# A change to a kernel

A Trainium2 kernel in raw Bass. Each change is traced through the code before it is run; then its result is given, and at the end why.

## The inputs

From the reference program:

~~~python
D_MODEL = 1024
BATCH = 1
SEQ = 512
DEPTH = 2
EXPAND = 2
E_WIDTH = EXPAND * D_MODEL
CONV_W = 3
CHUNK = 128
SG_HEADS = 8
SG_HEAD_DIM = E_WIDTH // SG_HEADS
N_MIXERS = 2
N_A = (DEPTH + 1) // 2
N_B = DEPTH // 2
EPS = 1e-6
kernel_name = "hybrid_shortconv_gmlp_adaln_encoder"
_drawn_inputs = setup_inputs
def setup_inputs(seed: int = 0) -> dict:
    key = jax.random.key(seed)
    ks = jax.random.split(key, 16)
    f32 = jnp.float32
    D, E = D_MODEL, E_WIDTH
    x = jax.random.normal(ks[0], (BATCH, SEQ, D), f32)
    c = jax.random.normal(ks[1], (BATCH, D), f32)
    norm_g = 1.0 + 0.05 * jax.random.normal(ks[2], (DEPTH, D), f32)
    w_mod = 0.2 * D ** -0.5 * jax.random.normal(ks[3], (DEPTH, D, 3 * D), f32)
    b_mod = 0.02 * jax.random.normal(ks[4], (DEPTH, 3 * D), f32)
    a_w_in = D ** -0.5 * jax.random.normal(ks[5], (N_A, D, 4 * E), f32)
    a_w_conv = CONV_W ** -0.5 * jax.random.normal(ks[6], (N_A, E, CONV_W), f32)
    a_w_out = E ** -0.5 * jax.random.normal(ks[7], (N_A, E, D), f32)
    b_w_in = D ** -0.5 * jax.random.normal(ks[8], (N_B, D, 3 * E), f32)
    b_ln_g = 1.0 + 0.05 * jax.random.normal(ks[9], (N_B, E), f32)
    b_ln_b = 0.02 * jax.random.normal(ks[10], (N_B, E), f32)
    b_w_s = CHUNK ** -0.5 * jax.random.normal(ks[11], (N_B, SG_HEADS, CHUNK, CHUNK), f32)
    b_b_s = 1.0 + 0.1 * jax.random.normal(ks[12], (N_B, SG_HEADS, CHUNK), f32)
    b_w_out = E ** -0.5 * jax.random.normal(ks[13], (N_B, E, D), f32)
    final_g = 1.0 + 0.05 * jax.random.normal(ks[14], (D,), f32)
    return {"x": x, "c": c, "norm_g": norm_g, "w_mod": w_mod, "b_mod": b_mod,
            "a_w_in": a_w_in, "a_w_conv": a_w_conv, "a_w_out": a_w_out,
            "b_w_in": b_w_in, "b_ln_g": b_ln_g, "b_ln_b": b_ln_b,
            "b_w_s": b_w_s, "b_b_s": b_b_s, "b_w_out": b_w_out,
            "final_g": final_g}
def setup_inputs(seed=0):
    import zlib
    import numpy as np
    out = dict(_drawn_inputs(seed))
    spreads = {}
    factors = {'norm_g': 5.288, 'b_mod': 3.064, 'b_ln_g': 45.952, 'b_ln_b': 189.746, 'b_b_s': 23.921}
    for name, (base, spread) in spreads.items():
        noise = np.random.default_rng([zlib.crc32(name.encode()), seed]).standard_normal(out[name].shape)
        drawn = base * np.exp(spread * noise) if base else spread * noise
        out[name] = __import__('jax').numpy.asarray(drawn.astype(out[name].dtype))
    for name, factor in factors.items():
        out[name] = (out[name] * factor).astype(out[name].dtype)
    return out
~~~

## The kernel

This version passes the check below. Parts that the changes do not touch are left out, as marked.

~~~python
from contextlib import ExitStack
import numpy as np
import concourse.bass as bass
from concourse import mybir
F32 = mybir.dt.float32
F32R = mybir.dt.float32r
ACT = mybir.ActivationFunctionType
ALU = mybir.AluOpType
P = 128
D = 1024
S = 512
E = 2048
KD = D // P
KE = E // P
NCH = S // P
HALF = S // 2
EPS = 1e-6
SLOT = 1024
RING = 4
N_RSQRT = 6
X_STEPS = KD + 2 + 1
SQUARES = KD + 2
SQ_STEPS = 1 + 6 + 2
SQ_START = 5
DIRECT = (3, 5)
FREE = 2
WARM = (15, 3, 12)
WARM_END = 8
LEAD = 3
PAIRS = KE // 2
DPAIRS = KD // 2
W_AOUT = 8 * PAIRS
W_BV = W_AOUT + 4 * DPAIRS
W_BUZ = W_BV + 16
W_BOUT = W_BUZ + 4 * PAIRS
W_END = W_BOUT + 4 * DPAIRS
Q_END = 4 * DPAIRS + 4 * PAIRS + W_END
Q_MINUS_W = Q_END - W_END
START_ORDER = (["s0"] * 4 + [0] + ["s1"] * 4 + [2, 1] + ["s2"] * 4 + [3] + ["s3"] * 4
               + [5, 4, "m0", 6, "m1", 7, "m2", "m3", 8, 9, 10])
S_AT = [[q for q, what in enumerate(START_ORDER) if what == f"s{kp}"] for kp in range(4)]
CUT_ORDER = [what for what in START_ORDER if not isinstance(what, str)]
Q_START = len(START_ORDER)
A_ORDER = ["m0", 0, 1, "m1", 2, 3, "m2", 4, "m3", 5, 6, 7]
A_MOD_AT = [A_ORDER.index(f"m{k}") for k in range(4)]
A_W_AT = [A_ORDER.index(k) for k in range(8)]
A_Q0 = Q_START - len(A_ORDER)
C_NORM = 0
C_BMOD = C_NORM + 2 * KD
C_C = C_BMOD + 6 * KD
C_LNG = C_C + KD
C_LNB = C_LNG + KE
C_FG = C_LNB + KE
C_CONV = C_FG + KD
N_COL = C_CONV + 3 * KE
def build(nc, stream, xt, cols_d, wst_d, bs_d, out):
    ctx = ExitStack()
    with ctx:
        def sb(name, shape, dt=F32):
            return ctx.enter_context(nc.sbuf_tensor(name, shape, dt))
        def sem(name):
            return ctx.enter_context(nc.semaphore(name))
        raw = sb("raw", [P, RING, SLOT])
        w_hi = sb("w_hi", [P, RING, SLOT], F32R)
        w_lo = sb("w_lo", [P, RING, SLOT], F32R)
        x = sb("x", [P, KD, S])
        h_hi = sb("h_hi", [P, KD, S], F32R)
# ... lines 68 to 72 left out
        vn_lo = sb("vn_lo", [P, 2, S], F32R)
        rs_bc = sb("rs_bc", [P, 8 * P])
        bs_bc = sb("bs_bc", [P, 8 * P])
        tmp = sb("tmp", [P, 4, S])
        work = sb("work", [P, 2, S])
        ssum = sb("ssum", [P, S])
        term = sb("term", [P, 2, P])
        acc = sb("acc", [P, 2, S])
        cols = sb("cols", [P, N_COL])
        silu_c = sb("silu_c", [P, KD])
        mod = sb("mod", [P, 6 * KD])
        amp = sb("amp", [P, 2 * KD])
        variance = sb("variance", [P, NCH])
        rstd = sb("rstd", [P, NCH])
        ln_rstd = sb("ln_rstd", [P, NCH])
        bstat = sb("bstat", [P, NCH, 4, 6])
        mv = sb("mv", [P, NCH, 2])
        ident = sb("ident", [P, P])
        minus_half = sb("minus_half", [P, NCH])
        ones = sb("ones", [P, P])
        ones_r = sb("ones_r", [P, P], F32R)
        pp = [ctx.enter_context(nc.psum_tensor(f"pp{b}", [P, S], F32)) for b in range(4)]
        p_aux = ctx.enter_context(nc.psum_tensor("p_aux", [P, 4, S], F32))
        p_small, p_rstd = p_aux[:, 0, :], p_aux[:, 1, :]
        p_pair = [p_aux[:, 2 + u, :] for u in range(2)]
        landed = [sem(f"landed{j}") for j in range(RING)]
        consumed = sem("consumed")
        hi_cut = sem("hi_cut")
        blocks = sem("blocks")
        cols_in, x_in, ws_in, bs_in = sem("cols_in"), [sem(f"x_in{k}") for k in range(4)], sem("ws_in"), sem("bs_in")
        consts = sem("consts")
        sc_ready = sem("sc_ready")
        acc_used = sem("acc_used")
        ws_hi_cut, ws_cut = sem("ws_hi_cut"), sem("ws_cut")
        rs_summed = sem("rs_summed")
        sq_ready = sem("sq_ready")
        sq_odd = sem("sq_odd")
        direct_done = sem("direct_done")
        sq_added = sem("sq_added")
        stat_sum, var_ready, power_ready = sem("stat_sum"), sem("var_ready"), sem("power_ready")
        half_done = sem("half_done")
        diag_ready, rstd_bc = sem("diag_ready"), sem("rstd_bc")
        rstd_copied = sem("rstd_copied")
        amp_ready = sem("amp_ready")
        h_scaled = sem("h_scaled")
        h_made, h_hi_cut, h_cut = sem("h_made"), sem("h_hi_cut"), sem("h_cut")
        cg_ready, xh_used, sz_ready, bg_used = sem("cg_ready"), sem("xh_used"), sem("sz_ready"), sem("bg_used")
        y_cut = sem("y_cut")
        x_updated = sem("x_updated")
        v_gelu, v_cut = sem("v_gelu"), sem("v_cut")
        u_gelu = sem("u_gelu")
        vn_cut, sv_done, sv_used = sem("vn_cut"), sem("sv_done"), sem("sv_used")
        z_silu = sem("z_silu")
        out_ready, out_sent = sem("out_ready"), sem("out_sent")
        dve_step = sem("dve_step")
        def q_round(q):
            return 16 * (q // RING + 1)
        ALL = slice(0, S)
        halves = [slice(0, HALF), slice(HALF, S)]
        def x_squared(k):
            return tmp[:, k, :] if k < 4 else (rs_bc, bs_bc)[k // 2 - 2][:, S * (k % 2):S * (k % 2 + 1)]
        def last_bank(layer, half):
            return 2 * ((layer + 1 + half) % 2)
        def v_bank(st):
            return pp[(st + 2) % 4]
        p_half = [p_rstd, p_pair[0]]
        free_at_start = {"act": [sz_ready, u_gelu, z_silu], "pe": [sv_done, blocks],
                         "dve": [bg_used, y_cut, x_updated, v_cut]}
        block = ctx.enter_context(nc.Block())
        @block.sync
        def _(sp):
            sp.dma_start(cols[:, :], cols_d[:, :]).then_inc(cols_in, 16)
            for k in range(4):
                sp.dma_start(x[:, 2 * k:2 * k + 2, :], xt[:, 2 * k:2 * k + 2, :]).then_inc(x_in[k], 16)
            for q in range(RING):
                sp.dma_start(raw[:, q, :], stream[q, :, :]).then_inc(landed[q], 16)
            with sp.Fori(1, Q_END // RING) as r:
                for j in range(RING):
                    sp.wait_ge(consumed, RING * r + (j - RING + 1))
                    sp.dma_start(raw[:, j, :], stream[RING * r + j, :, :]).then_inc(landed[j], 16)
            for n in range(KD):
                half, k = n // DPAIRS, 2 * (n % DPAIRS)
                sp.wait_ge(out_ready, 2 * n + 2)
                at = slice(HALF * half, HALF * (half + 1))
                sp.dma_start(out[:, k:k + 2, at], x[:, k:k + 2, at]).then_inc(out_sent, 16)
            sp.wait_ge(out_sent, 16 * KD)
        @block.gpsimd
        def _(pool):
            pool.memset(ident[:, :], 0.0).then_inc(consts, 1)
            pool.memset(ones[:, :], 1.0).then_inc(consts, 1)
            pool.wait_ge(consts, 2)
            pool.affine_select(out=ident[:, :], in_=ident[:, :], compare_op=ALU.not_equal, fill=1.0, base=0,
                               pattern=[[-1, P]], channel_multiplier=1).then_inc(consts, 1)
            pool.memset(minus_half[:, :], -0.5).then_inc(consts, 1)
            pool.wait_ge(consts, 4)
            for n, k in enumerate((3, 5)):
                pool.wait_ge(sq_ready, k + 1)
                if n:
                    pool.wait_ge(sq_odd, n)
                pool.tensor_tensor(work[:, 0, :], work[:, 0, :] if n else x_squared(1), x_squared(k),
                                   ALU.add).then_inc(sq_odd, 1)
            for k in range(N_RSQRT):
                pool.wait_ge(var_ready, k + 1)
                pool.tensor_tensor(rstd[:, :], variance[:, :], minus_half[:, :], ALU.pow).then_inc(power_ready, 1)
                if k == 0:
                    pool.wait_ge(rstd_copied, 1)
                    for kp in range(1, DPAIRS + 2):
                        if kp > 1:
                            kt = 2 * kp - 3
                            pool.wait_ge(h_hi_cut, kt + 1)
                            pool.wait_ge(h_cut, kt)
                            pool.tensor_tensor(h_lo[:, kt, :], tmp[:, kt % 4, :], h_hi[:, kt, :].bitcast(F32),
                                               ALU.subtract).then_inc(h_cut, 1)
                        for kt in (2 * kp, 2 * kp + 1):
                            if kt < KD:
                                if kt >= 4:
                                    pool.wait_ge(h_cut, kt - 3)
                                pool.tensor_tensor(tmp[:, kt % 4, :], x[:, kt, :], work[:, 1, :],
                                                   ALU.mult).then_inc(h_scaled, 1)
                if k in (0, 2):
                    pool.wait_ge(stat_sum, k + 1)
                    pool.memset(ssum[:, :], 0.0).then_inc(sq_added, 1)
        @block.scalar
        def _(act):
            for s in free_at_start["act"]:
                act.sem_inc(s, FREE)
            def cut_hi(w, slot, land, first=False):
                act.wait_ge(landed[slot[1]], land)
                if not first:
                    act.wait_ge(blocks, 2 * w - (2 * LEAD - FREE))
                act.activation(w_hi[:, slot[0], :], raw[:, slot[1], :], ACT.Copy).then_inc(hi_cut, 1)
            def cut_hi_start(w):
                q = START_ORDER.index(w)
                cut_hi(w, (w % 4, q % 4), q_round(q), first=w < LEAD)
            def cut_hi_late(n, s):
                w = s + LEAD
                cut_hi(4 * n + w, (w % 4, w % 4), 16 * (n + Q_MINUS_W // 4 + w // 4 + 1))
            def h_tiles(layer, done, tiles, at):
                for k in tiles:
                    act.wait_ge(h_scaled, done + k + 1)
                    act.activation(tmp[:, k % 4, at], tmp[:, k % 4, at], ACT.Identity,
                                   scale=amp[:, KD * layer + k:KD * layer + k + 1],
                                   bias=mod[:, 3 * KD * layer + k:3 * KD * layer + k + 1]).then_inc(h_made, 1)
                    act.wait_ge(h_made, done + k + 1)
                    act.activation(h_hi[:, k, at], tmp[:, k % 4, at], ACT.Copy).then_inc(h_hi_cut, 1)
            act.wait_ge(cols_in, 16)
            act.activation(silu_c[:, :], cols[:, C_C:C_C + KD], ACT.Silu).then_inc(sc_ready, 1)
            for k in range(KD):
                act.wait_ge(x_in[k // 2], 16)
                act.activation(x_squared(k), x[:, k, :], ACT.Square).then_inc(sq_ready, 1)
            for kp, before, after in ((0, [0], [2]), (1, [1], []), (2, [3], [5]), (3, [4], [6])):
                if kp == 0:
                    act.wait_ge(consts, 3)
                    act.wait_ge(power_ready, 1)
                    act.wait_ge(sq_added, SQ_START)
                    for st in range(2):
                        ins = act.activation(work[:, 0, P * st:P * (st + 1)], ident[:, :], ACT.Copy,
                                             scale=rstd[:, st:st + 1])
                    ins.then_inc(diag_ready, 1)
                    cut_hi_start(0)
                    act.wait_ge(h_scaled, 2)
                    act.activation(work[:, 1, :], p_rstd[:, :], ACT.Copy).then_inc(rstd_copied, 1)
                if kp:
                    for w in before:
                        cut_hi_start(w)
                act.wait_ge(amp_ready, kp + 1)
                h_tiles(0, 0, (2 * kp, 2 * kp + 1), ALL)
                for w in after:
                    cut_hi_start(w)
            act.dma_start(rs_bc[:, :], wst_d[:, :]).then_inc(ws_in, 16)
            act.dma_start(bs_bc[:, :], bs_d[:, :]).then_inc(bs_in, 16)
            for u in range(2):
                act.wait_ge(blocks, FREE + 9)
                act.wait_ge(h_cut, KD)
                act.activation(tmp[:, 2 + u, :], pp[u][:, :], ACT.Copy).then_inc(cg_ready, 1)
            cut_hi_start(7)
            cut_hi_start(8)
            for u in range(2):
                act.wait_ge(blocks, FREE + 10 + u + 1)
                act.activation(tmp[:, u, :], p_pair[u][:, :], ACT.Silu).then_inc(sz_ready, 1)
            cut_hi_start(9)
            cut_hi_start(10)
            with act.Fori(1, PAIRS) as i:
                for s in range(8):
                    q = A_Q0 + A_W_AT[s]
                    cut_hi(8 * i + (s + LEAD), ((s + LEAD) % 4, q % 4), 48 * i + q_round(q))
                    if s == 2:
                        act.wait_ge(y_cut, 2 * i + FREE)
                        for u in range(2):
                            act.wait_ge(blocks, 16 * i + (FREE + 2 + u + 1))
                            act.activation(tmp[:, 2 + u, :], pp[u][:, :], ACT.Copy).then_inc(cg_ready, 1)
                    if s == 6:
                        for u in range(2):
                            act.wait_ge(blocks, 16 * i + (FREE + 10 + u + 1))
                            act.activation(tmp[:, u, :], pp[u][:, :], ACT.Silu).then_inc(sz_ready, 1)
            def square_x(layer, j):
                for u in range(2):
                    act.wait_ge(x_updated, 2 * j + (X_STEPS * layer + FREE + u + 2))
                    act.wait_ge(sq_added, 2 * j + (SQ_START + SQ_STEPS * layer + 1))
                    act.activation(tmp[:, 2 + u, :], x[:, bass.ds(2 * j + u, 1), :], ACT.Square).then_inc(sq_ready, 1)
            def square_half(layer, half):
                for u in range(2):
                    act.wait_ge(x_updated, X_STEPS * layer + FREE + 1 + 6 + 2 * half + u + 1)
                    if half == 1:
                        act.wait_ge(stat_sum, 2 * layer + 2)
                    act.activation(work[:, 1, HALF * u:HALF * (u + 1)], x[:, 6 + u, halves[half]],
                                   ACT.Square).then_inc(sq_ready, 1)
            act.wait_ge(ws_in, 16)
            act.activation(ws[:, :, 0, :], rs_bc[:, :].rearrange("q (h p) -> q h p", p=P),
                           ACT.Copy).then_inc(ws_hi_cut, 1)
            act.wait_ge(consts, 3)
            act.activation(ones_r[:, :], ones[:, :], ACT.Copy).then_inc(ws_hi_cut, 1)
            with act.Fori(0, DPAIRS - 1) as j:
                for s in range(4):
                    cut_hi_late(j + W_AOUT // 4, s)
                square_x(0, j)
            act.wait_ge(rs_summed, 1)
            for n in range(2):
                act.activation(rs_bc[:, n * S:(n + 1) * S], p_pair[n][:, :], ACT.Copy).then_inc(sv_used, 1)
            last = W_AOUT // 4 + DPAIRS - 1
            cut_hi_late(last, 0)
            square_half(0, 0)
            cut_hi_late(last, 1)
            cut_hi_late(last, 2)
            h_tiles(1, KD, [0, 1], halves[0])
            cut_hi_late(last, 3)
            h_tiles(1, KD, [2, 3, 4], halves[0])
            square_half(0, 1)
            h_tiles(1, KD, [5], halves[0])
            cut_hi_late(W_BV // 4, 0)
            h_tiles(1, KD, [6, 7], halves[0])
            h_tiles(1, 2 * KD, range(6), halves[1])
            cut_hi_late(W_BV // 4, 1)
            h_tiles(1, 2 * KD, [6, 7], halves[1])
            def v_gelus(c, sts, wait):
                for st in sts:
                    act.wait_ge(*wait(st))
                    act.activation(tmp[:, st, :], v_bank(st)[:, :], ACT.Gelu).then_inc(v_gelu, 1)
            act.wait_ge(h_cut, 3 * KD)
            v_gelus(0, (0, 1), lambda st: (half_done, 4))
            for s in range(2, 4):
                cut_hi_late(W_BV // 4, s)
            v_gelus(0, (2, 3), lambda st: (blocks, FREE + 2 * W_BV + 6 + st - 1))
            with act.Fori(1, 4) as c:
                for s in range(4):
                    cut_hi_late(c + W_BV // 4, s)
                act.wait_ge(v_cut, 4 * c + FREE)
                v_gelus(c, range(NCH), lambda st: (blocks, 8 * c + (FREE + 2 * W_BV + 6 + st // 2 + 1)))
            with act.Fori(0, PAIRS) as i:
                for s in range(4):
                    cut_hi_late(i + W_BUZ // 4, s)
# ... lines 324 to 329 left out
                for u in range(2):
                    act.wait_ge(blocks, 8 * i + (FREE + 2 * W_BUZ + 6 + u + 1))
                    act.activation(tmp[:, u, :], pp[u][:, :], ACT.Silu).then_inc(z_silu, 1)
            with act.Fori(0, DPAIRS - 1) as j:
                for s in range(4):
                    cut_hi_late(j + W_BOUT // 4, s)
# ... lines 336 to 340 left out
        def _(pe):
            for s in free_at_start["pe"]:
                pe.sem_inc(s, FREE)
            def unit(out, stationary, rhs_hi, rhs_lo, kts, first, last):
                for n, kt in enumerate(kts):
                    hi, lo = stationary(n)
                    pe.matmul(out, hi, rhs_hi(kt), start=first and n == 0, stop=False)
                    pe.matmul(out, hi, rhs_lo(kt), start=False, stop=False)
                    mm = pe.matmul(out, lo, rhs_hi(kt), start=False, stop=last and n == len(kts) - 1)
                return mm
            def weights(ring, u, width=256):
                return lambda n: tuple(a[:, ring, width * n + P * u:width * n + P * (u + 1)] for a in (w_hi, w_lo))
            def rows(a, at=ALL):
                return lambda kt: a[:, kt, at]
            def keep_clock(n):
                for _ in range(n):
                    pe.matmul(pp[3][:, 0:P], ones[:, :], ones[:, :], start=True, stop=True)
            def mod_columns(pairs, used, begun=False):
                pe.wait_ge(consumed, used)
                for col, parts in pairs:
                    for n, part in enumerate(parts):
                        mm = pe.matmul(p_small[:, col:col + 1], part, ones[:, 0:1], start=n == 0 and not begun,
                                       stop=n == len(parts) - 1, skip_group_check=begun)
                mm.then_inc(acc_used, 1)
            def group_columns(n, used):
                mod_columns([(2 * n + t, [acc[:, n, P * t:P * (t + 1)]]) for t in range(2)], used)
            def half_sums(layer, half):
                pe.wait_ge(sq_added, SQ_START + SQ_STEPS * layer + 1 + 6 + half + 1)
                for st in range(2):
                    pe.matmul(p_half[half][:, st:st + 1], ssum[:, HALF * half + P * st:HALF * half + P * (st + 1)],
                              ones[:, 0:1], start=st == 0, stop=False, skip_group_check=True)
                pe.wait_ge(sq_ready, KD + SQUARES * layer + 6 + 2 * half + 2)
                for st in range(2):
                    mm = pe.matmul(p_half[half][:, st:st + 1], work[:, 1, HALF + P * st:HALF + P * (st + 1)],
                                   ones[:, 0:1], start=False, stop=True, skip_group_check=True)
                mm.then_inc(stat_sum, 1)
            def broadcast(out, n, at):
                pe.wait_ge(diag_ready, n)
                pe.matmul(out, ones[:, :], work[:, 0, at], start=True, stop=True).then_inc(rstd_bc, 1)
            def start_columns(kp):
                mod_columns([(4 * kp + t, [acc[:, kp % 2, P * t:P * (t + 1)]]) for t in range(4)], S_AT[kp][3] + 1,
                            begun=kp == 0)
            def direct_columns():
                for n, kt in enumerate(DIRECT):
                    q = S_AT[0][kt // 2]
                    pe.wait_ge(landed[q % 4], q_round(q))
                    for t in range(4):
                        at = S * (kt % 2) + P * t
                        mm = pe.matmul(p_small[:, t:t + 1], raw[:, q % 4, at:at + P], silu_c[:, kt:kt + 1],
                                       start=n == 0 and t == 0, stop=False, skip_group_check=True)
                    mm.then_inc(direct_done, 1)
# ... lines 392 to 404 left out
            for kp in range(4):
                w = (0, 1, 3, 4)[kp]
                pe.wait_ge(consumed, START_ORDER.index(w) + 1)
                def part(b, u, n, stationary, moving, start, stop):
                    at = slice(S * n + P * (2 * b + u), S * n + P * (2 * b + u + 1))
                    return pe.matmul(pp[2 * b + u][:, :], stationary[:, w % 4, at], moving[:, 2 * kp + n, :],
                                     start=start, stop=stop)
                for n in range(2):
                    k = 2 * kp + n
                    if k == 0:
                        pe.wait_ge(h_hi_cut, 1)
                        for s in (w_hi, w_lo):
                            for b in range(2):
                                for u in range(2):
                                    part(b, u, n, s, h_hi, s is w_hi, False)
                    pe.wait_ge(h_cut, k + 1)
                    for b in range(2):
                        for u in range(2):
                            if k:
                                part(b, u, n, w_hi, h_hi, False, False)
                                part(b, u, n, w_lo, h_hi, False, False)
                            mm = part(b, u, n, w_hi, h_lo, False, k == KD - 1)
                        if n == 1:
# ... lines 428 to 430 left out
                w = (2, 5)[kp // 2]
                pe.wait_ge(consumed, START_ORDER.index(w) + 1)
                for u in range(2):
                    for n in range(2):
                        k = 2 * kp + n
                        at = slice(256 * (k % 4) + P * u, 256 * (k % 4) + P * (u + 1))
                        mm = unit(p_pair[u][:, :], lambda _: (w_hi[:, w % 4, at], w_lo[:, w % 4, at]),
                                  rows(h_hi), rows(h_lo), (k,), k == 0, k == KD - 1)
                    if kp % 2:
                        mm.then_inc(blocks, 1)
            pe.wait_ge(xh_used, 2)
            for w in (6, 7):
                pe.wait_ge(consumed, START_ORDER.index(w) + 1)
                for u in range(2):
                    unit(pp[2 + u][:, :], weights(w % 4, u), rows(h_hi), rows(h_lo), range(4 * (w - 6), 4 * (w - 5)),
# ... lines 446 to 448 left out
            pe.wait_ge(sz_ready, 2 + FREE)
            with pe.Fori(1, PAIRS) as i:
                for s in range(8):
                    q = A_Q0 - 12 + A_W_AT[s + 8 - LEAD] if s < LEAD else A_Q0 + A_W_AT[s - LEAD]
                    pe.wait_ge(consumed, 12 * i + (q + 1))
                    if s == 0:
                        pe.wait_ge(sz_ready, 2 * i + FREE)
# ... lines 456 to 464 left out
                    if s in (4, 6):
                        n = s // 2 - 2
                        group_columns(n, 12 * i + (A_Q0 + A_MOD_AT[2 * n + 1] + 1))
            def out_slot(layer, w0, j, s):
                pe.wait_ge(consumed, 4 * j + (w0 + s + Q_MINUS_W + 1))
                pe.wait_ge(y_cut, KE * layer + 4 * (s + 1) + FREE)
            def out_product(layer, w0, j):
                for s in range(4):
                    out_slot(layer, w0, j, s)
                    for u in range(2):
                        if s == 0:
                            pe.wait_ge(x_updated, 2 * j + (X_STEPS * layer + FREE + u))
                        unit(pp[2 * layer + u][:, :], weights(s, u), rows(y_hi), rows(y_lo),
                             range(4 * s, 4 * s + 4), s == 0, s == 3).then_inc(blocks, 1)
# ... lines 479 to 495 left out
            pe.wait_ge(sz_ready, KE + FREE)
            with pe.Fori(0, DPAIRS - 1) as j:
                out_product(0, W_AOUT, j)
            pe.wait_ge(ws_cut, 1)
# ... lines 500 to 507 left out
            def v_tile(st, s, n):
                kt = 2 * s + n
                left_hi, left_lo = (a[:, kt, P * st:P * (st + 1)] for a in (h_hi, h_lo))
                right_hi, right_lo = (a[:, s, S * n:S * (n + 1)] for a in (w_hi, w_lo))
                pe.matmul(v_bank(st)[:, :], left_hi, right_hi, start=kt == 0, stop=False)
                pe.matmul(v_bank(st)[:, :], left_hi, right_lo, start=False, stop=False)
                return pe.matmul(v_bank(st)[:, :], left_lo, right_hi, start=False, stop=kt == KD - 1)
            for half in range(2):
# ... lines 516 to 519 left out
                for s in range(4):
                    pe.wait_ge(consumed, W_BV + s + Q_MINUS_W + 1)
                    for n in range(2):
                        pe.wait_ge(h_cut, KD * (1 + half) + 2 * s + n + 1)
# ... lines 524 to 532 left out
                if half == 0:
                    mm.then_inc(half_done, 2)
            with pe.Fori(1, 4) as c:
                for s in range(4):
                    pe.wait_ge(consumed, 4 * c + (W_BV + s + Q_MINUS_W + 1))
                    for st in range(NCH):
                        if s == 0:
# ... lines 540 to 544 left out
            pe.wait_ge(v_gelu, 14)
            with pe.Fori(0, PAIRS) as i:
                for s in range(4):
                    pe.wait_ge(consumed, 4 * i + (W_BUZ + s + Q_MINUS_W + 1))
                    if s == 0:
                        pe.wait_ge(u_gelu, 2 * i + FREE)
# ... lines 551 to 570 left out
            pe.wait_ge(u_gelu, KE + FREE)
            with pe.Fori(0, DPAIRS - 1) as j:
                out_product(1, W_BOUT, j)
            pe.wait_ge(z_silu, KE + FREE)
# ... lines 575 to 580 left out
        def _(dve):
            for s in free_at_start["dve"]:
                dve.sem_inc(s, FREE)
            dve.sem_inc(x_updated, 1)
            at = [0]
            def step(ins):
                ins.then_inc(dve_step, 1)
                at[0] = at[0] + 1
                return at[0]
            def after(n):
                dve.wait_ge(dve_step, n)
            def loop(start, end, steps, body):
                base = at[0]
                with dve.Fori(start, end) as i:
                    at[0] = i * steps + (base - start * steps)
                    body(i)
                at[0] = base + (end - start) * steps
            def f32(ap):
                return ap.bitcast(F32)
            def cut_lo(n, slot):
                dve.wait_ge(hi_cut, n)
                dve.tensor_tensor(w_lo[:, slot[0], :], raw[:, slot[1], :], f32(w_hi[:, slot[0], :]),
                                  ALU.subtract).then_inc(consumed, 1)
            def cut_lo_start(w):
                cut_lo(CUT_ORDER.index(w) + 1, (w % 4, START_ORDER.index(w) % 4))
            def cut_lo_late(n, s):
                w = s + LEAD
                cut_lo(4 * n + (w + 1), (w % 4, w % 4))
            start_at = [None, 0]
            def start_tile(kp, kt):
                q, n = S_AT[kp][kt // 2], kt % 2
                a, w = acc[:, kp % 2, :], raw[:, q % 4, S * n:S * (n + 1)]
                if n == 0:
                    dve.wait_ge(landed[q % 4], q_round(q))
                if kt:
                    dve.wait_ge(*start_at)
                    ins = dve.scalar_tensor_tensor(out=a, in0=w, scalar=silu_c[:, kt:kt + 1], in1=a,
                                                   op0=ALU.mult, op1=ALU.add)
                else:
                    ins = dve.tensor_scalar(a, w, silu_c[:, kt:kt + 1], None, ALU.mult)
                if n == 0:
                    start_at[:] = dve_step, step(ins)
                else:
                    ins.then_inc(consumed, 1)
                    start_at[:] = consumed, q + 1
            def release(n):
                dve.wait_ge(direct_done, n + 1)
                dve.sem_inc(consumed, 1)
            def start_tiles(kp, *kts):
                for kt in kts:
                    start_tile(kp, kt)
            def mod_slot(rq, land, half, buf, used, wait_acc=None):
# ... lines 633 to 635 left out
                if half:
                    dve.wait_ge(consumed, used)
                for n in range(4):
                    kt = 4 * half + n
                    w = raw[:, rq, 256 * n:256 * (n + 1)]
                    a = acc[:, buf, 0:256]
                    if kt == 0:
                        ins = dve.tensor_scalar(a, w, silu_c[:, kt:kt + 1], None, ALU.mult)
                    else:
                        if n:
                            after(at[0])
                        ins = dve.scalar_tensor_tensor(out=a, in0=w, scalar=silu_c[:, kt:kt + 1], in1=a,
                                                       op0=ALU.mult, op1=ALU.add)
                    if n < 3:
                        step(ins)
                    else:
                        ins.then_inc(consumed, 1)
            def add_squares(layer, ready, n, src, where):
                dve.wait_ge(sq_ready, ready + (KD + SQUARES * layer))
                dve.wait_ge(sq_added, n + (SQ_START + SQ_STEPS * layer))
                dve.tensor_tensor(ssum[:, where], ssum[:, where], src, ALU.add).then_inc(sq_added, 1)
            def rsqrt(k, src, scale, n):
                dve.tensor_scalar(variance[:, 0:n], src, scale, EPS, ALU.mult, ALU.add).then_inc(var_ready, 1)
            def diagonals(k, n, first):
                dve.wait_ge(power_ready, k)
                for st in range(n):
                    ins = dve.tensor_scalar(work[:, 0, P * (first + st):P * (first + st + 1)], ident[:, :],
                                            rstd[:, st:st + 1], None, ALU.mult)
                    if st < n - 1:
                        step(ins)
                ins.then_inc(diag_ready, 1)
            def scale_pair(kp, scale, where):
                for k in (2 * kp, 2 * kp + 1):
                    dve.tensor_tensor(tmp[:, k % 4, where], x[:, k, where], scale, ALU.mult).then_inc(h_scaled, 1)
            def cut_h_pair(done, kp, where):
                for k in (2 * kp, 2 * kp + 1):
                    cut_h_tile(done, k, where)
            def cut_h_tile(done, k, where):
                dve.wait_ge(h_hi_cut, done + k + 1)
                dve.tensor_tensor(h_lo[:, k, where], tmp[:, k % 4, where], f32(h_hi[:, k, where]),
                                  ALU.subtract).then_inc(h_cut, 1)
            for n, k in enumerate((2, 4, 6, 7)):
# ... lines 678 to 680 left out
                dve.tensor_tensor(ssum[:, :], ssum[:, :] if n else x_squared(0), x_squared(k),
                                  ALU.add).then_inc(sq_added, 1)
            dve.wait_ge(sc_ready, 1)
            start_tiles(0, 0)
            dve.wait_ge(sq_odd, 2)
            dve.wait_ge(sq_added, 4)
            dve.tensor_tensor(ssum[:, :], ssum[:, :], work[:, 0, :], ALU.add).then_inc(sq_added, 1)
            start_tiles(0, 1)
            dve.wait_ge(stat_sum, 1)
# ... lines 690 to 695 left out
            ins.then_inc(diag_ready, 1)
            start_tiles(0, 6)
            for n in range(len(DIRECT)):
                release(n)
            start_tiles(0, 7)
            dve.wait_ge(rstd_bc, 1)
            scale_pair(0, p_rstd[:, :], ALL)
            for kp in range(4):
                if kp == 2:
                    cut_lo_start(3)
                dve.wait_ge(acc_used, kp + 1)
                k = 2 * kp
                n = step(dve.scalar_tensor_tensor(out=amp[:, k:k + 2], in0=p_small[:, 4 * kp:4 * kp + 2], scalar=1.0,
                                                  in1=cols[:, C_BMOD + KD + k:C_BMOD + KD + k + 2],
                                                  op0=ALU.add, op1=ALU.add))
                m = step(dve.tensor_tensor(mod[:, k:k + 2], p_small[:, 4 * kp + 2:4 * kp + 4],
                                           cols[:, C_BMOD + k:C_BMOD + k + 2], ALU.add))
                after(m)
                dve.tensor_tensor(amp[:, k:k + 2], amp[:, k:k + 2], cols[:, C_NORM + k:C_NORM + k + 2],
                                  ALU.mult).then_inc(amp_ready, 1)
                if kp != 2:
                    cut_lo_start((0, 1, 3, 4)[kp])
                if kp < 3:
                    start_tiles(kp + 1, *((0, 1) if kp in (0, 2) else (0,)))
                cut_h_tile(0, 2 * kp, ALL)
                if kp < 3:
                    start_tiles(kp + 1, *((2, 3) if kp in (0, 2) else (1, 2, 3)))
                if kp < 3:
                    start_tiles(kp + 1, 4, 5, 6, 7)
                if kp % 2 == 0:
                    cut_lo_start((2, 5)[kp // 2])
            def group_slot(i, k):
                if isinstance(i, int):
                    q = START_ORDER.index(f"m{k}")
                    mod_slot(q % 4, q_round(q), k % 2, k // 2, q, 4 if k % 2 == 0 else None)
                else:
                    q = A_Q0 + A_MOD_AT[k]
                    mod_slot(q % 4, 48 * i + q_round(q), k % 2, k // 2, 12 * i + q,
                             2 * i + (3 + k // 2) if k % 2 == 0 else None)
            def convolve(i, u, n, t):
                w = cols[:, bass.ds(2 * i + (C_CONV + KE * t + u), 1)]
                if t == 1:
                    dve.wait_ge(xh_used, 2 * i + (u + 1))
                    return step(dve.tensor_scalar(work[:, u, :], tmp[:, 2 + u, :], w, None, ALU.mult))
                after(n)
                to, fro = ((1, S), (0, S - 1)) if t == 0 else ((0, S - 1), (1, S))
                return step(dve.scalar_tensor_tensor(out=work[:, u, to[0]:to[1]], in0=tmp[:, 2 + u, fro[0]:fro[1]],
                                                     scalar=w, in1=work[:, u, to[0]:to[1]],
                                                     op0=ALU.mult, op1=ALU.add))
            def layer_a(i):
                first = isinstance(i, int)
                def cut(s):
                    if first:
                        cut_lo_start(s + LEAD)
                    else:
                        q = A_Q0 + A_W_AT[s]
                        cut_lo(8 * i + (s + LEAD + 1), ((s + LEAD) % 4, q % 4))
                if not first:
                    group_slot(i, 0)
                    cut(0)
                    cut(1)
                    group_slot(i, 1)
                    cut(2)
                    cut(3)
                    group_slot(i, 2)
                else:
                    group_slot(i, 0)
                    cut(3)
                    group_slot(i, 1)
                for u in range(2):
                    dve.wait_ge(cg_ready, 2 * i + (u + 1))
                    dve.wait_ge(blocks, 16 * i + (FREE + (10 if first else 6 + u + 1)))
                    dve.tensor_tensor(tmp[:, 2 + u, :], tmp[:, 2 + u, :], pp[2 + u][:, :],
                                      ALU.mult).then_inc(xh_used, 1)
                cut(4)
                n = [convolve(i, u, None, 1) for u in range(2)]
                n = [convolve(i, u, n[u], 0) for u in range(2)]
                n = [convolve(i, u, n[u], 2) for u in range(2)]
                if first:
                    group_slot(i, 2)
                group_slot(i, 3)
                cut(5)
                cut(6)
                for u in range(2):
                    after(n[u])
                    dve.wait_ge(sz_ready, 2 * i + (FREE + u + 1))
                    n[u] = step(dve.tensor_tensor(work[:, u, :], work[:, u, :], tmp[:, u, :], ALU.mult))
                cut(7)
                for u in range(2):
                    after(n[u])
                    dve.wait_ge(blocks, 16 * i + (FREE + 14 + u + 1))
                    dve.tensor_tensor(work[:, u, :], work[:, u, :], pp[2 + u][:, :], ALU.mult).then_inc(bg_used, 1)
                cut_y(i, bg_used, 2 * i + FREE)
                dve.wait_ge(acc_used, 2 * i + 6)
                step(dve.tensor_tensor(mod[:, bass.ds(4 * i + 16, 4)], p_small[:, 0:4],
                                       cols[:, bass.ds(4 * i + (C_BMOD + 16), 4)], ALU.add))
            def cut_y(i, made, base):
                n = []
                for u in range(2):
                    dve.wait_ge(made, base + (u + 1))
                    n.append(step(dve.tensor_scalar(y_hi[:, bass.ds(2 * i + u, 1), :], work[:, u, :], 1.0, None,
                                                    ALU.mult)))
                for u in range(2):
                    after(n[u])
                    dve.tensor_tensor(y_lo[:, bass.ds(2 * i + u, 1), :], work[:, u, :],
                                      f32(y_hi[:, bass.ds(2 * i + u, 1), :]), ALU.subtract).then_inc(y_cut, 1)
            layer_a(0)
            loop(1, PAIRS, 4 * 3 + 3 * 2 + 2 + 2 + 1, layer_a)
            def gate(layer, k):
                c = 3 * KD * layer + 2 * KD
                return mod[:, bass.ds(k + c, 1)] if not isinstance(k, int) else mod[:, c + k:c + k + 1]
            def update_x(layer, j):
                for u in range(2):
                    w = (W_AOUT, W_BOUT)[layer]
                    dve.wait_ge(blocks, 8 * j + (FREE + 2 * w + 6 + u + 1))
                    xa = x[:, bass.ds(2 * j + u, 1), :]
                    dve.scalar_tensor_tensor(out=xa, in0=pp[2 * layer + u][:, :], scalar=gate(layer, 2 * j + u), in1=xa,
                                             op0=ALU.mult, op1=ALU.add).then_inc(x_updated, 1)
                for u in range(2):
                    add_squares(layer, 2 * j + (u + 1), 2 * j + (u + 1), tmp[:, 2 + u, :], ALL)
            def update_half(layer, half):
                w = (W_AOUT, W_BOUT)[layer]
                for u in range(2):
# ... lines 819 to 823 left out
                    dve.scalar_tensor_tensor(out=xa, in0=pp[last_bank(layer, half) + u][:, 0:HALF],
                                             scalar=gate(layer, 6 + u), in1=xa,
                                             op0=ALU.mult, op1=ALU.add).then_inc(x_updated, 1)
                    if u == 0 and layer == 1:
                        add_half(layer, half)
            def add_half(layer, half):
                add_squares(layer, 6 + 2 * half + 1, 6 + half + 1, work[:, 1, 0:HALF], halves[half])
            def start_rstd(k, half):
                dve.wait_ge(stat_sum, k if k < 4 else k - 1)
                rsqrt(k, p_half[half][:, 0:2], 1.0 / D, 2)
# ... lines 834 to 837 left out
            dve.scalar_tensor_tensor(
                out=amp[:, KD:2 * KD], in0=mod[:, 4 * KD:5 * KD], scalar=1.0,
                in1=cols[:, C_NORM + KD:C_NORM + 2 * KD], op0=ALU.add, op1=ALU.mult)
            with dve.Fori(0, DPAIRS - 1) as j:
                for s in range(4):
                    cut_lo_late(j + W_AOUT // 4, s)
# ... lines 844 to 880 left out
            def v_parts(c, sts):
                n = {}
                for st in sts:
                    dve.wait_ge(v_gelu, 4 * c + (st + 1))
                    step(dve.bn_stats(bstat[:, st, bass.ds(c, 1), :], tmp[:, st, :]))
                    n[st] = step(dve.tensor_scalar(y_hi[:, bass.ds(4 * c, 4), P * st:P * (st + 1)],
                                                   tmp[:, st, :].rearrange("p (m e) -> p m e", e=P), 1.0, None,
                                                   ALU.mult))
                    if st > sts[0]:
                        v_low(c, st - 1, n)
                v_low(c, sts[-1], n)
            def v_low(c, st, n):
                after(n[st])
                dve.tensor_tensor(y_lo[:, bass.ds(4 * c, 4), P * st:P * (st + 1)],
                                  tmp[:, st, :].rearrange("p (m e) -> p m e", e=P),
                                  f32(y_hi[:, bass.ds(4 * c, 4), P * st:P * (st + 1)]),
                                  ALU.subtract).then_inc(v_cut, 1)
            def layer_b_v(c):
                for s in range(4):
                    cut_lo_late(c + W_BV // 4, s)
                v_parts(c, range(NCH))
# ... lines 902 to 914 left out
            def layer_b_uz(i):
# ... lines 916 to 921 left out
                for st in range(NCH):
                    src_hi, src_lo = (a[:, bass.ds(2 * i, 2), P * st:P * (st + 1)] for a in (y_hi, y_lo))
                    n.append(step(dve.scalar_tensor_tensor(out=vt[:, :, st, :], in0=f32(src_hi),
                                                           scalar=mv[:, st, 0:1], in1=f32(src_lo),
                                                           op0=ALU.subtract, op1=ALU.add)))
                for st in range(NCH):
                    after(n[st])
# ... lines 929 to 938 left out
                for u in range(2):
                    n.append(step(dve.scalar_tensor_tensor(
                        out=term[:, u, :], in0=rs_bc[:, bass.ds(P * i, P)],
                        scalar=cols[:, bass.ds(2 * i + (C_LNB + u), 1)], in1=bs_bc[:, bass.ds(P * i, P)],
                        op0=ALU.mult, op1=ALU.add)))
                cut_lo_late(i + W_BUZ // 4, 2)
                dve.wait_ge(vn_cut, 4 * i + 4)
# ... lines 946 to 948 left out
                for u in range(2):
                    dve.wait_ge(sv_done, 2 * i + (FREE + u + 1))
                    after(n[u])
                    tb = term[:, u, :].unsqueeze(1).broadcast_to([P, NCH, P])
                    n[u] = step(dve.scalar_tensor_tensor(out=out[u], in0=mixed[u][:, :, 0, :], scalar=gain[u], in1=tb,
                                                         op0=ALU.mult, op1=ALU.add))
                for u in range(2):
                    after(n[u])
                    dve.scalar_tensor_tensor(out=out[u], in0=mixed[u][:, :, 1, :], scalar=gain[u], in1=out[u],
                                             op0=ALU.mult, op1=ALU.add).then_inc(sv_used, 1)
                n = []
                for u in range(2):
# ... lines 961 to 968 left out
                cut_y(i, dve_step, n[0] - 1)
            loop(0, PAIRS, 4 + 4 + 2 + 2 + 2 + 2 + 2, layer_b_uz)
            dve.sem_inc(x_updated, 1)
            with dve.Fori(0, DPAIRS - 1) as j:
                for s in range(4):
                    cut_lo_late(j + W_BOUT // 4, s)
# ... lines 975 to 986 left out
def _slot(w, row, col, n_tiles, width):
    part = w[row:row + n_tiles * P, col:col + width].reshape(n_tiles, P, width)
    return part.transpose(1, 0, 2).reshape(P, n_tiles * width)
def _stream(w_mod, a_in, a_out, b_in, b_out):
    def mod_group(g, half):
        return _slot(w_mod[g // 12], 512 * half, 256 * (g % 12), 4, 256)
    w = []
    for i in range(PAIRS):
        for col in (2 * E, 3 * E, 0, E):
            w += [_slot(a_in, 512 * half, col + 256 * i, 4, 256) for half in range(2)]
    for j in range(DPAIRS):
        w += [_slot(a_out, 512 * s, 256 * j, 4, 256) for s in range(4)]
    for c in range(4):
        w += [_slot(b_in, 256 * s, 2 * E + 512 * c, 2, 512) for s in range(4)]
    for i in range(PAIRS):
        for col in (E, 0):
            w += [_slot(b_in, 512 * half, col + 256 * i, 4, 256) for half in range(2)]
# ... lines 1004 to 1008 left out
    def start_slot(kp, j):
        parts = [_slot(w_mod[0], 256 * j, col + 256 * kp, 2, 256).reshape(P, 2, 256) for col in (D, 0)]
        return np.concatenate(parts, axis=2).reshape(P, SLOT)
    def from_order(order, i, base):
        for n, what in enumerate(order):
            if not isinstance(what, str):
                yield w[base + what]
            elif what[0] == "s":
                yield start_slot(int(what[1]), order[:n].count(what))
            else:
                k = int(what[1])
                yield mod_group(8 + 2 * i + k // 2, k % 2)
    q = list(from_order(START_ORDER, 0, 0))
    for i in range(1, PAIRS):
        q += from_order(A_ORDER, i, 8 * i + LEAD)
    q += w[8 * PAIRS + LEAD:]
    return np.stack(q)
def kernel(x, c, norm_g, w_mod, b_mod, a_w_in, a_w_conv, a_w_out, b_w_in, b_ln_g, b_ln_b, b_w_s, b_b_s, b_w_out,
           final_g):
    import concourse.bacc as bacc
    from concourse.bass_utils import run_bass_kernel_spmd
    a = {k: np.asarray(v) for k, v in dict(x=x, c=c, norm_g=norm_g, w_mod=w_mod, b_mod=b_mod, a_w_in=a_w_in,
# ... lines 1031 to 1041 left out
    args = [nc.dram_tensor(f"in_{n}", v.shape, F32, kind="ExternalInput").ap() for n, v in arrays.items()]
    out = nc.dram_tensor("out_t", (P, KD, S), F32, kind="ExternalOutput").ap()
# ... lines 1044 to 1047 left out
~~~

## The check

Each version is built for the chip and then run in the instruction-level simulator with its race detector on. The run must end, and the outputs must be finite and agree with the reference within bounds. A version can fail by a data race, a semaphore race, a deadlock, NaN or inf, wrong values, a read of memory that it has not written, or a refusal by the build. The simulator fills memory that was never written with NaN and refuses most reads of bytes that still belong to an earlier tile. The race detector takes semaphore waits and drains, with what follows from them, as order. Queue order serves between TensorE's matmuls and transposes, except in the row-tile case below; on another engine it does not order a compute instruction's write after an earlier compute instruction's read, whatever the distance. It also counts as data races, when nothing orders them, two engines on one PSUM bank and 32-partition quadrant, reads included; two matmuls from different row tiles of one tiling mode into one bank and quadrant; and two Pool instructions in which different Q7 cores both read or both write the same 16 partitions, the cores being counted from each operand's start partition. A wait on an engine's compute instruction covers its earlier compute instructions. Most reads of SBUF or PSUM bytes last written under another tensor's name are refused, padding included.

## Change 1, to the kernel above

~~~diff
--- before.py
+++ after.py
@@ -125,6 +125,8 @@
         z_silu = sem("z_silu")
         out_ready, out_sent = sem("out_ready"), sem("out_sent")
         dve_step = sem("dve_step")
+        neg_cut, lo_begun = sem("neg_cut"), sem("lo_begun")
+        lo_in = [sem(f"lo_in{j}") for j in range(RING)]
         def q_round(q):
             return 16 * (q // RING + 1)
         ALL = slice(0, S)
@@ -192,6 +194,13 @@
                 if k in (0, 2):
                     pool.wait_ge(stat_sum, k + 1)
                     pool.memset(ssum[:, :], 0.0).then_inc(sq_added, 1)
+                if k == 0:
+                    with pool.Fori(1, PAIRS) as i:
+                        for s in range(8):
+                            pool.wait_ge(neg_cut, 8 * i + (s + 1 - 8))
+                            pool.sem_inc(lo_begun, 1)
+                            pool.dma_start(w_lo[:, (s + LEAD) % 4, :].bitcast(F32), raw[:, (A_Q0 + A_W_AT[s]) % 4, :],
+                                           accum_op=ALU.add).then_inc(lo_in[(s + LEAD) % 4], 16)
         @block.scalar
         def _(act):
             for s in free_at_start["act"]:
@@ -256,6 +265,7 @@
                 for s in range(8):
                     q = A_Q0 + A_W_AT[s]
                     cut_hi(8 * i + (s + LEAD), ((s + LEAD) % 4, q % 4), 48 * i + q_round(q))
+                    act.activation(w_lo[:, (s + LEAD) % 4, :], raw[:, q % 4, :], ACT.Copy, scale=-1.0).then_inc(neg_cut, 1)
                     if s == 2:
                         act.wait_ge(y_cut, 2 * i + FREE)
                         for u in range(2):
@@ -748,8 +758,8 @@
                     if first:
                         cut_lo_start(s + LEAD)
                     else:
-                        q = A_Q0 + A_W_AT[s]
-                        cut_lo(8 * i + (s + LEAD + 1), ((s + LEAD) % 4, q % 4))
+                        dve.wait_ge(lo_in[(s + LEAD) % 4], 32 * i + (16 * (s // 4 + 1) - 32))
+                        dve.memset(term[:, 0, 2 * s:2 * s + 2], 0.0).then_inc(consumed, 1)
                 if not first:
                     group_slot(i, 0)
                     cut(0)
~~~

### Trace

1. The diff, hunk by hunk.
- Semaphores: `neg_cut`, `lo_begun` and four `lo_in{j}`.
- Pool: after the k == 0 memset of `ssum`, a loop over i = 1..7, s = 0..7. It waits on `neg_cut`, increments `lo_begun`, and issues an accumulating DMA from a `raw` slot into `w_lo` slot (s+3)%4, seen as F32.
- ScalarE: after each `cut_hi` of the layer A loop, a Copy with scale -1.0 from the same `raw` slot into the same `w_lo` slot, incrementing `neg_cut`.
- VectorE: for i >= 1, `cut_lo` becomes a wait on `lo_in` and a two-column memset of `term[:, 0, ...]` that increments `consumed`.

2. Semaphores. Six more join roughly sixty printed names, and the Trainium skill's overview gives 256 per NeuronCore, so they fit. `lo_begun` is incremented 56 times and no line waits on it, so it cannot make a wait ambiguous.

3. Indices. `START_ORDER` has 4+1+4+2+4+1+4 = 20 entries plus 11, so Q_START = 31 and A_Q0 = 31 - 12 = 19. `A_W_AT` is [1, 2, 4, 5, 7, 9, 10, 11], so q is 20, 21, 23, 24, 26, 28, 29, 30 and the ring slots are 0, 1, 3, 0, 2, 0, 1, 2. Each trip adds 12 slots, a whole number of rings, so the static `% 4` holds in every trip. ScalarE and Pool use the same expression for `raw` and the same (s+3)%4 for `w_lo`. The weight is w = 8i+s+3, and 8i leaves the residue alone.

4. Counts of `neg_cut`. Pool waits for 8i+s-7: 1 at i=1, s=0; 25 at i=4, s=0; 56 at i=7, s=7. ScalarE makes 8 increments per trip for seven trips, in the same s order, so 56 exist. Each wait needs exactly the matching copy.

5. Counts of `lo_in`. Slot 3 gets s=0 and s=4, slot 0 gets s=1 and s=5, and so on: two DMAs of 16 per trip. The wait is 32i + 16(s//4+1) - 32. At i=1 this is 16 for s=0 and 32 for s=4; at i=4, 112 and 128; at i=7, 208 and 224. The total per semaphore is 7·32 = 224, so the last wait is met exactly.

6. Could two DMAs in flight share one `lo_in`? The skill's DMA page warns that early completions of a later DMA can fill an earlier one's count. The next DMA on slot 3 after s=0 is s=4, with w = 8i+7. Its `neg_cut` follows `act.wait_ge(blocks, 2 * w - (2 * LEAD - FREE))`, that is 16i+10, or FREE + 2(w-3). Those blocks include weight w-4 = 8i+3, whose matmuls wait on `consumed`, which that slot's memset raises only after its full `lo_in` wait. One DMA per semaphore is in flight.

7. Does ScalarE overwrite `w_lo` while TensorE still reads it? At i=1, s=0, w=11 goes to slot 3, last holding w=7. `cut_hi` waits for blocks 18 = FREE+16, all sixteen blocks of pair 0. The new copy follows that wait on the same queue. A unit's increment sits on its last matmul, which TensorE completes after its earlier matmuls, lo products included. At i=7, s=7, w=66 waits for 128 = FREE+126, which is weight 62's second block, again slot 2's previous user.

8. Is the accumulate ordered against the copy that seeds it? The skill says an accumulating DMA reads its destination and writes later with nothing holding the bytes. Here `pool.wait_ge(neg_cut, ...)` precedes the issue, and `neg_cut` is on the completing copy itself. No other instruction touches that slot before `lo_in`: VectorE no longer cuts it, and TensorE waits for `consumed`. The bytes read were written under `w_lo` by the copy.

9. The removed `dve.wait_ge(hi_cut, n)` also carried the order from the `w_hi` write to TensorE. In its place `neg_cut` comes after the hi copy on ScalarE, and a wait on an engine's compute instruction covers its earlier compute instructions. Then Pool, DMA, `lo_in`, memset, `consumed`, TensorE. `hi_cut` still rises once per weight, so the later `cut_lo_late` numbers hold.

10. Can SP refill `raw` under the ScalarE copy or under the DMA source read? SP waits on `consumed` for the slot's earlier use. That increment is the memset, after `lo_in` is full, hence after the DMA has read and after both ScalarE reads. Closed.

11. The memset's target. `term` is [P, 2, P]; columns 2s..2s+1 reach 15, in bounds. The printed reads and real writes of `term` are in layer_b_uz, after layer A, and the printed part writes whole rows there. layer_b_uz is partly left out; its hidden lines are not relied on. Repeated memsets of the same columns in trips i and i+1 are separated by `consumed`, then SP's refill or TensorE's blocks, on which VectorE waits again. No layer A read of `term` is printed.

12. `consumed` keeps VectorE as its only incrementer, one per slot in the same place in the order, so `mod_slot`'s `used` values and TensorE's thresholds stay. The replaced `cut_lo` made no `step`, so the loop's step count of 23 needs no change.

13. Could Pool's new loop block other Pool work? Before it, the k=0 branch completes the h tiles and the `ssum` memset, needing `stat_sum` 1. After it comes k=1, whose `var_ready` 2 is raised by `start_rstd` late in layer A's output products. In trips i = 1..7 of layer A nothing waits on Pool except `lo_in`. The cycle test: VectorE `cut(0)` needs the DMA, which needs ScalarE s=0, which needs `landed` and blocks of the previous pair. `cut(3)` needs ScalarE s=3, after the cg copies at s=2; those need `y_cut` 2i+2 (the previous pair's y) and blocks 16i+6, whose weights were cut earlier. The old `hi_cut` wait had those same prerequisites, and the DMA adds none. No cycle appears.

14. Values. The copy gives -hi, rounding to F32R on the write with the sign flipped; rounding a magnitude is the same for either sign if nearest rounding is used. The accumulate gives raw - hi. The residue of a 24-bit significand after the high part needs few bits, so F32 bits left unrounded in an F32R tensor should lose nothing material in the matmul.

15. Legality. The DMA page allows accumulation only from GpSimd, and this is a `pool.dma_start`. Source and destination are both F32 by the bitcast, so there is no cast. The shape [128, 1024] has 4 KiB contiguous rows, 128 leading partitions, with no repeated destination. ScalarE Copy with an immediate scale, SBUF to SBUF, is ordinary. One doubt remains: whether the builder objects to F32R matmul operands last written through an F32 view. The Trainium skill does not say.

16. The return to `cut_lo_late`: w=67 in slot 3 follows w=63. ScalarE waits for blocks 130 = FREE+128 before `hi_cut`, and VectorE writes `w_lo` after `hi_cut`, so the last DMA write and its matmuls are behind it.

17. Weighing. No race, miscount or cycle was found. The riskiest access is the DMA's read-modify-write of `w_lo`, closed before by `pool.wait_ge(neg_cut, 8 * i + (s + 1 - 8))` and after by the `lo_in` wait ahead of the `consumed` memset. The forecast is a pass, with the builder's treatment of the F32 view as the residual risk.

Verdict before the run: it passes the check (chance of passing: 77 in 100).

### Result

The version passed the check. It also gave the right result on a Trainium2 chip.

## Why change 1 passed

A near version failed with a semaphore race:

~~~text
SemaphoreRace: DVE (I-2834) increments semaphore 104:consumed from 32 to 33 and is not ordered after SP (I-3734)'s wait for it >= 32, which can be met by DVE (I-2828) (incremented it to 32) and also by this update: on hardware the wait may pass after either.
~~~

From that version to this one:

~~~diff
--- before.py
+++ after.py
@@ -126,5 +126,5 @@
         out_ready, out_sent = sem("out_ready"), sem("out_sent")
         dve_step = sem("dve_step")
-        neg_cut = sem("neg_cut")
+        neg_cut, lo_begun = sem("neg_cut"), sem("lo_begun")
         lo_in = [sem(f"lo_in{j}") for j in range(RING)]
         def q_round(q):
@@ -199,4 +199,5 @@
                         for s in range(8):
                             pool.wait_ge(neg_cut, 8 * i + (s + 1 - 8))
+                            pool.sem_inc(lo_begun, 1)
                             pool.dma_start(w_lo[:, (s + LEAD) % 4, :].bitcast(F32), raw[:, (A_Q0 + A_W_AT[s]) % 4, :],
                                            accum_op=ALU.add).then_inc(lo_in[(s + LEAD) % 4], 16)
@@ -759,5 +760,5 @@
                     else:
                         dve.wait_ge(lo_in[(s + LEAD) % 4], 32 * i + (16 * (s // 4 + 1) - 32))
-                        dve.sem_inc(consumed, 1)
+                        dve.memset(term[:, 0, 2 * s:2 * s + 2], 0.0).then_inc(consumed, 1)
                 if not first:
                     group_slot(i, 0)
~~~

The most fragile place is how `consumed` rises in trips i >= 1, where VectorE no longer does the subtraction but still owns the count.

SP's wait for 32 is `sp.wait_ge(consumed, RING * r + (j - RING + 1))` at r = 8, j = 3. It guards the refill of `raw` slot 3, last held by slot 31, `m0` of trip 1. By the printed order, the increment to 32 is that slot's last multiply-add in `mod_slot`, which the message calls I-2828. The next one, to 33, is `cut(0)`, the message's I-2834.

In the near version that was `dve.sem_inc(consumed, 1)`. The Trainium skill's PSUM page says a sequencer instruction waits only for earlier ones to be dispatched. The bare increment could therefore land before the multiply-add finishes and meet SP's wait, so SP could refill a slot still being read. The message names this ambiguity: either update can meet `>= 32`.

Here `dve.memset(term[:, 0, 2 * s:2 * s + 2], 0.0).then_inc(consumed, 1)` puts the increment on an engine instruction, which fires on completion in VectorE's FIFO. So 33 cannot precede 32.

`release` in the passing kernel also uses a bare `sem_inc`. Among its printed lines, `dve.wait_ge(*start_at)` in `start_tile` makes VectorE wait for earlier tiles first.

The trace in hindsight. The forecast was right. Step 12 came nearest: it kept `consumed` to one increment per slot in order, but never asked why a memset carries it, which is the fault that the near version's run shows. Steps 6 to 10 closed the DMA's read-modify-write soundly: one DMA per `lo_in` in flight, the seed ordered by `neg_cut`. Step 2's "roughly sixty" is a miscount: 52 semaphores are printed before the change, 58 with the six, which still fit in 256. Step 13 placed `var_ready` 2 late in layer A's output products, though the calls of `start_rstd` are in left-out lines; step 11 set aside the hidden part of `layer_b_uz`. Step 14 guessed at rounding and step 15 at the builder's view of F32 bytes under an F32R name: the build accepts this DMA's write from `raw` into `w_lo` through the F32 view, and the values hold in the simulator and on the chip.

To carry over. When an engine instruction that increments a shared counting semaphore is replaced, check whether the new increment rides on an engine instruction or is a bare sequencer increment, which can overtake an earlier instruction's completion increment on the same semaphore.
